# A change to a kernel

A Trainium2 kernel in raw Bass. Each change is traced through the code before it is run; then its result is given, and at the end why.

## The inputs

From the reference program:

~~~python
D_MODEL = 1024
BATCH = 1
SEQ = 512
DEPTH = 1
HEAD_DIM = 64
ROPE_THETA = 10000.0
NORM_EPS = 1e-6
NEG = -1e30
NSA_HEADS = 12
NSA_KV_GROUPS = 3
NSA_HPG = NSA_HEADS // NSA_KV_GROUPS
CMP_BLOCK = 32
CMP_STRIDE = 16
CMP_HIDDEN = 256
SLC_BLOCK = 64
SLC_TOPK = 16
WIN_SIZE = 512
SLC_Q_BLOCK = 64
WIN_Q_BLOCK = 128
DIL_PAIRS = ((128, 1), (512, 4), (2048, 16))
DIL_GROUPS = len(DIL_PAIRS)
DIL_HPG = 4
DIL_HEADS = DIL_GROUPS * DIL_HPG
DIL_NKEYS = max(w // d + 1 for w, d in DIL_PAIRS)
DIL_Q_BLOCK = 128
D_FF = 4 * D_MODEL
Q_A_COLS = NSA_HEADS * HEAD_DIM
KV_A_COLS = NSA_KV_GROUPS * HEAD_DIM
GATE_A_COLS = 3 * NSA_HEADS
QKV_B_COLS = DIL_HEADS * HEAD_DIM
IN_SIZES = (Q_A_COLS, KV_A_COLS, KV_A_COLS, KV_A_COLS, KV_A_COLS, KV_A_COLS, KV_A_COLS,
            GATE_A_COLS, QKV_B_COLS, QKV_B_COLS, QKV_B_COLS, D_MODEL, D_MODEL)
IN_COLS = sum(IN_SIZES)
SPLIT_POINTS = tuple(int(c) for c in np.cumsum(IN_SIZES)[:-1])
DEPTH_2 = 2
DIFF_HEADS = 4
SB_HEADS = 8
def setup_inputs(seed=0):
    out = dict(first_inputs(seed))
    for name, value in second_inputs(seed + 1).items():
        if name != "x":
            out[name + "_2"] = value
    return out
def setup_inputs(seed=0):
    import zlib
    import numpy as np
    out = dict(_drawn_inputs(seed))
    spreads = {}
    factors = {'norm1_g': 8.0,
     'q_norm_a': 8.0,
     'k_norm_cmp': 8.0,
     'k_norm_slc': 8.0,
     'k_norm_win': 8.0,
     'cmp_k_pos': 4.713,
     'q_norm_b': 8.0,
     'k_norm_b': 8.0,
     'norm2_g': 2.931,
     'norm_attn_2': 4.731,
     'b_gate_2': 8.0,
     'diff_lambda_2': 5.814,
     'diff_subln_2': 29.142,
     'norm_ffn_2': 4.293,
     'norm_final_2': 7.961}
    for name, (base, spread) in spreads.items():
        noise = np.random.default_rng([zlib.crc32(name.encode()), seed]).standard_normal(out[name].shape)
        drawn = base * np.exp(spread * noise) if base else spread * noise
        out[name] = __import__('jax').numpy.asarray(drawn.astype(out[name].dtype))
    for name, factor in factors.items():
        out[name] = (out[name] * factor).astype(out[name].dtype)
    return out
~~~

## The kernel

This version passes the check below. Parts that the changes do not touch are left out, as marked.

~~~python
from contextlib import ExitStack
import concourse.bass as bass
from concourse import mybir
F32 = mybir.dt.float32
F32R = mybir.dt.float32r
BF16 = mybir.dt.bfloat16
ALU = mybir.AluOpType
ACT = mybir.ActivationFunctionType
AX_X = mybir.AxisListType.X
P = 128
S = 512
D = 1024
QT = S // P
KT = D // P
HD = 64
HALF = HD // 2
EPS = 1e-6
BANK = 512
NEG = -1e30
CMP_HEADS = 4
# ... lines 21 to 24 left out
CMP_N, CMP_PAD, CMP_STRIDE, CMP_LEN = 31, 32, 16, 32
# ... lines 26 to 28 left out
RAW_RING, SPLIT_RING = 2, 3
# ... lines 30 to 34 left out
C_COS, C_SIN, C_COSC, C_SINC, C_VALID, C_ID = 0, 256, 512, 576, 640, 641
C_ALL = C_ID + P
M_ALL = N_MASK * P + QT * CMP_PAD
# ... lines 38 to 40 left out
        self.kts = max(p[5] + p[2] for p in pieces)
        self.width = max(p[6] + p[4] for p in pieces)
class Panel:
    def __init__(self, blocks, width, kts=None, rope=None, turn=False, twice=False, query=False, dest=None, tile0=0,
                 col=0, src=None, up=False, group=0, tiles=0, split_at=None):
        self.blocks, self.width, self.kts = blocks, width, kts
        self.rope, self.turn, self.twice, self.query = rope, turn, twice, query
        self.dest, self.tile0, self.col, self.src = dest, tile0, col, src
        self.up, self.group, self.tiles, self.split_at = up, group, tiles, split_at
def panel(pieces, kts=KT, row=0, **what):
# ... lines 51 to 53 left out
        at, ps = 0, []
# ... lines 55 to 59 left out
    return Panel(blocks, at, kts=kts, **what)
# ... lines 61 to 64 left out
    first = [
        ("norm", [], dict(gain="norm1")),
        ("proj", [
            panel([(w, qa, 512)], rope=G_QA, dest="qa", tile0=0, query=True),
            panel([(w, qa + 512, 256)], rope=G_QA, dest="qa", tile0=4, query=True),
            panel([(w, ks, 192)], rope=G_KS, dest="ks", tile0=0, twice=True),
# ... lines 71 to 77 left out
        ("turn", [], dict(src="y_nsa", tiles=6, tile0=0)),
# ... lines 79 to 84 left out
        ("turn", [], dict(src="y_dil", tiles=2, tile0=6)),
# ... lines 86 to 94 left out
    layer = [
        ("norm", [], dict(gain="norm_attn")),
        ("proj", [
            panel([(w, 0, 512)], rope=-1, dest="dq", tile0=0, query=True),
            panel([(w, 512, 512)], rope=-1, dest="dk", tile0=0),
            panel([(w, 1024, 512)], dest="dv", col=0)], dict(who="diff")),
        ("attend", [], dict(who="diff")),
        ("subln", [], {}),
        ("turn", [], dict(src="y_diff", tiles=4, tile0=0, gain="subln")),
# ... lines 104 to 108 left out
        ("turn", [], dict(src="y_diff", tiles=4, tile0=4)),
# ... lines 110 to 116 left out
    for kind, panels, how in first + layer:
# ... lines 118 to 120 left out
        for g, kts in enumerate(how["groups"]):
# ... lines 122 to 131 left out
def attention_units(who):
    units, sets = [], 0
    for i in range(QT):
# ... lines 135 to 147 left out
        if who == "dil":
            for h0 in range(0, DIL_HPG, 2):
                for g in range(DIL_GROUPS):
                    for hh in range(2):
                        j0 = max(0, i - 1) if g == 0 else 0
                        off, own = ((BAND, CAUSAL), (MOD4, MOD4C), (MOD16, MOD16C))[g]
                        units.append(dict(i=i, h=g * DIL_HPG + h0 + hh, br=g, set=sets, slot=g * 2 + hh, size=6, vd=HD,
                                          head0=h0, width=(i + 1 - j0) * P, j0=j0, nj=i + 1 - j0,
                                          masks=[((j - j0) * P, own if j == i else off) for j in range(j0, i + 1)]))
# ... lines 157 to 180 left out
def build(nc, A, out):
    first, layer = make_plan()
    stages = first + layer
# ... lines 184 to 189 stand in the diff
            for b in p.blocks:
                b.raw = len(blocks)
                b.spl, b.direct = n_split, n_direct
                if b.split:
                    n_split += 1
                else:
                    n_direct += 1
                blocks.append(b)
        last = n == len(first) - 1 or n == len(stages) - 1 or stages[n + 1][0] == "compress"
        how["spl_ahead"] = n_split + (0 if last else SPLIT_RING)
    per_layer_blocks = len(blocks) - layer_block0
    assert per_layer_blocks % (RAW_RING * SPLIT_RING) == 0 and len(first) > 0
    def adds(stage):
# ... lines 203 to 209 stand in the diff
            ropes = [p for p in panels if p.rope is not None]
            turns = [p for p in panels if p.rope is not None or p.turn]
            tiles = sum(turn_tiles(p) for p in turns)
            normed = [p for p in ropes if p.rope >= 0]
            a.update(staged=QT * len(panels), squares=len(normed), mean=len(normed), root=len(normed),
                     scaled=len(ropes), crossed=len(ropes), roped=len(ropes), turned_ps=tiles, turned=tiles)
# ... lines 216 to 244 left out
        spl = sum(b.split for p in panels for b in p.blocks)
        a.update(split_blocks=spl)
# ... lines 247 to 249 left out
    total, per_layer = {}, {}
    for n, st in enumerate(stages):
# ... lines 252 to 256 left out
    def value(st, name, n, loop):
        v = st[2]["base"].get(name, 0) + n
        return v if loop is None else v + loop * per_layer[name]
    with ExitStack() as ctx:
        def sb(name, shape, dt=F32, scope=ctx):
            return scope.enter_context(nc.sbuf_tensor(name, shape, dt))
        def sem(name):
            return ctx.enter_context(nc.semaphore(name))
        x_sb = sb("x_sb", [P, QT, D])
# ... lines 266 to 269 left out
        tables = sb("tables", [P, C_ALL])
        masks = sb("masks", [P, M_ALL], BF16)
        ident_b = sb("ident_b", [P, P], BF16)
        gains = sb("gains", [P, 6, HD])
        gcos, gsin = sb("gcos", [P, QT, HD]), sb("gsin", [P, QT, HD])
        small = sb("small", [P, 192])
        gcol = sb("gcol", [P, 4, KT])
        bgate = sb("bgate", [P, 2 * KT])
        sub_col = sb("sub_col", [P, 4])
# ... lines 279 to 284 left out
        ident = tables[:, C_ID:C_ID + P]
        def four(t):
            return [t[:, n, :] for n in range(4)]
        with ExitStack() as r:
            m_hi, m_lo = sb("m_hi", [P, KT, S], F32R, r), sb("m_lo", [P, KT, S], F32R, r)
        with ExitStack() as r:
# ... lines 291 to 299 stand in the diff
        with ExitStack() as r:
            sb("m_hi_six", [P, 6, S], F32, r)
            dil_pT = sb("dil_pT", [P, 2, BANK], F32, r)
# ... lines 303 to 339 left out
            stage_two = two_bufs[0]
        with ExitStack() as r:
            gate_T = sb("gate_T", [P, 16, S], F32, r)
# ... lines 343 to 358 stand in the diff
                 "acted out_ready cmp_den").split()
        sm = {n: sem(n) for n in names}
        sm["stage_end"] = stage_end
        sm["direct_used"] = direct_used
        stored = sem("stored")
        block = ctx.enter_context(nc.Block())
        def staging(st):
            return dict(nsa=(stage_s, stage_t, stage_u), dil=stage_dil, diff=(stage_s, stage_t, stage_u),
                        stick=(None, None, stage_two))[st[2]["who"]]
        def of_blocks(n, scale, loop):
            return n * scale if loop is None else n * scale + loop * (per_layer_blocks * scale)
        def view(ring, slot, b):
            return ring[:, slot, 0:b.kts * b.width].rearrange("p (k n) -> p k n", k=b.kts)
# ... lines 372 to 383 left out
        class Splitter:
            def __init__(self, eng, which):
                self.eng, self.which, self.next = eng, which, 0
            def upto(self, st, n, loop):
                while self.next < min(n, st[2]["spl_ahead"]):
                    b = split_list[self.next]
                    slot = b.spl % SPLIT_RING
                    n_el = b.kts * b.width
                    if self.which == "hi":
                        self.eng.wait_ge(landed[b.raw % RAW_RING], landing(b, loop))
                        if b.spl >= SPLIT_RING:
                            self.eng.wait_ge(products, of_blocks(b.spl - SPLIT_RING + 1, 4, loop))
                        nc.scalar.activation(w_hi[:, slot, 0:n_el], raw[:, b.raw % RAW_RING, 0:n_el],
                                             ACT.Copy).then_inc(w_hi_ready, 1)
                    else:
                        self.eng.wait_ge(w_hi_ready, of_blocks(b.spl + 1, 1, loop))
                        nc.vector.tensor_tensor(w_lo[:, slot, 0:n_el], raw[:, b.raw % RAW_RING, 0:n_el],
                                                w_hi[:, slot, 0:n_el].bitcast(F32),
                                                ALU.subtract).then_inc(w_lo_ready, 1)
                    self.next += 1
        def last_block(p):
            return p.blocks[-1].spl
        def bank_count(p, q, loop):
            n = 4 * last_block(p) + q + 1
# ... lines 408 to 415 stand in the diff
            return (lambda t: sub_col[:, 1:2]) if st[2].get("gain") == "subln" else None
        def bufs(who):
            return dict(nsa=nsa_bufs, dil=dil_bufs, diff=two_bufs, stick=two_bufs)[who]
        def evac(eng, st, loop, units, t, pT, copy, args, name):
            u = units[t]
            eng.wait_ge(sm["probs_turned"], value(st, "probs_turned", t + 1, loop))
            if t >= 4:
                eng.wait_ge(sm["outs"], value(st, "outs", t - 3, loop))
            n = slice(0, u["nj"] * P)
# ... lines 425 to 431 stand in the diff
                    if prev is not None and prev.split:
                        sp.wait_ge(w_lo_ready, of_blocks(prev.spl + 1, 1, loop))
                    elif prev is not None:
                        sp.wait_ge(direct_used, prev.direct + 1)
                    dst = raw[:, b.raw % RAW_RING, 0:b.kts * b.width].rearrange("p (k n) -> p k n", k=b.kts)
# ... lines 437 to 442 left out
            with sp.Fori(0, LAYERS) as loop:
                loads(blocks[layer_block0:], loop)
            sp.wait_ge(stored, 16 * QT)
        @block.scalar
# ... lines 447 to 459 stand in the diff
                    nc.scalar.activation(hi[:, tile0 + t, :], ps[t % 8][:, :], ACT.Copy,
                                         scale=1.0 if gain is None else gain(t)).then_inc(sm["split_hi"], 1)
            def proj(st, loop):
# ... lines 463 to 466 left out
                def finish(p, tp):
                    for c in range(turn_tiles(p)):
                        act.wait_ge(sm["turned_ps"], value(st, "turned_ps", tp + c + 1, loop))
# ... lines 470 to 479 left out
                for k, p in enumerate(panels):
# ... lines 481 to 486 left out
                        act.wait_ge(sm["turned_ps"], value(st, "turned_ps", tp + turn_tiles(pending), loop))
                    for i in range(QT):
                        act.wait_ge(products, bank_count(p, i, loop))
                        b = ps[p.set + i]
                        if p.dest == "nsa_v":
                            nc.scalar.activation(v_nsa[:, i, :], b[:, 0:384], ACT.Copy)
                            ins = nc.scalar.activation(g_nsa[:, i, :], b[:, 384:420], ACT.Sigmoid)
# ... lines 494 to 509 left out
                    if roped:
                        n_roped += 1
                        if p.rope >= 0:
# ... lines 513 to 515 left out
                            nc.scalar.activation(small[:, 32:32 + n], small[:, 0:n], ACT.Sqrt).then_inc(sm["root"], 1)
# ... lines 517 to 520 left out
            def compress(st, loop):
# ... lines 522 to 525 left out
                for n in range(CMP_HEADS):
                    r = slice(n * CMP_PAD, (n + 1) * CMP_PAD)
                    ins = nc.scalar.activation(vc[r, :, n, :], ps[5][r, 0:192].rearrange("p (g d) -> p g d", g=3),
                                               ACT.Copy)
                ins.then_inc(sm["cmp_v"], 1)
                act.wait_ge(sm["mean"], value(st, "mean", 1, loop))
                nc.scalar.activation(small[0:96, 1:2], small[0:96, 1:2], ACT.Sqrt).then_inc(sm["root"], 1)
                act.wait_ge(sm["turned_ps"], value(st, "turned_ps", 1, loop))
                for n in range(2):
                    r = slice(n * HD, (n + 1) * HD)
                    ins = nc.scalar.activation(kc_T[r, :, n, :],
                                               ps[6][r, 0:96].rearrange("p (g c) -> p g c", g=3), ACT.Copy)
                ins.then_inc(sm["turned"], 1)
            def attend(st, loop):
                who = st[2]["who"]
# ... lines 541 to 546 stand in the diff
                    if s < len(units):
                        u = units[s]
                        W, o = u["width"], u["set"]
                        src = ps[s % 4][:, 0:W]
# ... lines 551 to 563 left out
                        else:
                            if u["slot"] == 0 and u["before"] is not None:
                                act.wait_ge(sm["combined"], value(st, "combined", u["before"] + 1, loop))
                            act.wait_ge(sm["negmax"], value(st, "negmax", s + 1, loop))
                            nc.scalar.activation(probs[:, s % 4, 0:W], src, ACT.Exp,
                                                 bias=negmax_t[:, u["place"], u["slot"]:u["slot"] + 1],
                                                 accum_out=den_t[:, u["place"], u["slot"]:u["slot"] + 1]
# ... lines 571 to 598 left out
            def add(st, loop):
                for p in st[1]:
                    spl.upto(st, last_block(p) + SPLIT_RING, loop)
            def ffn(st, loop):
                gated = st[2]["gated"]
                m = 0
                for k, p in enumerate(st[1]):
# ... lines 606 to 608 left out
                    for q in range(p.tiles + 1):
# ... lines 610 to 616 left out
                        if q >= 1:
                            t = m + q - 1
                            act.wait_ge(sm["mixed"], value(st, "mixed", t + 1, loop))
                            nc.scalar.activation(m_hi[:, p.tile0 + q - 1, :], hid_m[:, t % 2, :],
                                                 ACT.Copy).then_inc(sm["split_hi"], 1)
                    m += p.tiles
            def stage(st, loop):
                kind = st[0]
                if kind == "norm":
                    norm(st, loop)
                    turn(st, loop, h_hi, KT, 0, lambda t: gain_col(st)[:, t:t + 1])
                elif kind == "turn":
                    turn(st, loop, m_hi, st[2]["tiles"], st[2]["tile0"], turn_gain(st))
# ... lines 630 to 654 stand in the diff
        @block.gpsimd
        def _(pool):
            def proj(st, loop):
                stage_s, stage_t, stage_u = staging(st)
                n_sq = n_rope = staged = 0
                for k, p in enumerate(st[1]):
# ... lines 661 to 668 left out
                    if p.rope >= 0:
                        n_sq += 1
                        nc.gpsimd.tensor_tensor(stage_t[:, :, 0:p.width], stage_s[:, :, 0:p.width],
                                                stage_s[:, :, 0:p.width], ALU.mult).then_inc(sm["squares"], 1)
                    n_rope += 1
                    pool.wait_ge(sm["scaled"], value(st, "scaled", n_rope, loop))
# ... lines 675 to 681 left out
            def attend(st, loop):
                units, _ = attention_units("stick")
                probs = bufs("stick")[0]
                for s, u in enumerate(units):
                    W = u["width"]
# ... lines 687 to 689 left out
            def mix(st, loop):
                for t in range(8):
                    pool.wait_ge(sm["parts"], value(st, "parts", t + 1, loop))
                    nc.gpsimd.tensor_tensor(part_a[:, t % 2, :], part_a[:, t % 2, :], part_b[:, t % 2, :],
                                            ALU.add).then_inc(sm["mixed"], 1)
                    pool.wait_ge(sm["split_hi"], value(st, "split_hi", t + 1, loop))
                    nc.gpsimd.tensor_tensor(h_lo[:, t, :], part_a[:, t % 2, :], h_hi[:, t, :].bitcast(F32),
                                            ALU.subtract).then_inc(sm["split_lo"], 1)
            def ffn(st, loop):
                t = 0
                for p in st[1]:
                    if not p.up:
                        continue
                    for q in range(p.tiles):
                        pool.wait_ge(sm["split_hi"], value(st, "split_hi", t + 1, loop))
                        nc.gpsimd.tensor_tensor(m_lo[:, p.tile0 + q, :], hid_m[:, t % 2, :],
                                                m_hi[:, p.tile0 + q, :].bitcast(F32),
                                                ALU.subtract).then_inc(sm["split_lo"], 1)
                        t += 1
            def stage(st, loop):
                f = dict(proj=proj, attend=attend, mix=mix, ffn=ffn).get(st[0])
                if f and not (st[0] == "attend" and st[2]["who"] != "stick") and not (st[0] == "proj" and st[2]["who"] == "stick"):
                    f(st, loop)
                    pool.drain().then_inc(stage_end, 1)
# ... lines 714 to 739 stand in the diff
                               A["lam_inits"][bass.ds(loop, 1)].to_broadcast([P, 2])).then_inc(col_in, 16)
                pool.dma_start(lam_in[:, :],
                               A["diff_lambda_2"][bass.ds(loop, 1)].rearrange("a r d -> a (r d)").to_broadcast(
                                   [P, 4 * HD])).then_inc(col_in, 16)
                for st in layer:
                    stage(st, loop)
            pool.dma_start(g_final[:, :], A["norm_final_2"].unsqueeze(0).to_broadcast([P, D])).then_inc(consts_in, 16)
        @block.vector
        def _(dve):
            spl = Splitter(dve, "lo")
            def turn(st, loop, hi, lo, tiles, tile0, gain):
                for t in range(tiles):
                    dve.wait_ge(sm["split_hi"], value(st, "split_hi", t + 1, loop))
                    nc.vector.scalar_tensor_tensor(lo[:, tile0 + t, :], ps[t % 8][:, :],
                                                   1.0 if gain is None else gain(t),
# ... lines 755 to 773 stand in the diff
                for k, p in enumerate(st[1]):
                    spl.upto(st, last_block(p) + SPLIT_RING, loop)
                    staged += QT
                    if p.rope is None:
                        if p.turn:
# ... lines 779 to 817 left out
                        dve.sem_inc(sm["scaled"], 1)
# ... lines 819 to 823 left out
                        dve.wait_ge(sm["turned_ps"], value(st, "turned_ps", tiles, loop))
# ... lines 825 to 880 left out
            def combine(st, loop, who, u, half):
# ... lines 882 to 954 left out
                nc.vector.tensor_tensor(y, y, parts[:, 256:384], ALU.add)
            def attend(st, loop):
                who = st[2]["who"]
                units, sets = attention_units(who)
                pT = bufs(who)[1]
# ... lines 960 to 965 stand in the diff
                    dve.drain()
                    nc.vector.tensor_reduce(small[:, 0:2], prod, AX_X, ALU.add).then_inc(sm["lam_dots"], 1)
                    dve.wait_ge(sm["lam_exps"], value(st, "lam_exps", 1, loop))
                    nc.vector.tensor_tensor(sub_col[:, 3:4], small[:, 3:4], small[:, 2:3], ALU.subtract)
# ... lines 970 to 1032 left out
            def mix(st, loop):
                for k, p in enumerate(st[1]):
                    spl.upto(st, last_block(p) + SPLIT_RING, loop)
                    dve.wait_ge(products, bank_count(p, 3, loop))
                    for q in range(2):
                        t = 2 * k + q
                        if t >= 2:
                            dve.wait_ge(sm["split_lo"], value(st, "split_lo", t - 1, loop))
                        nc.vector.tensor_tensor(part_a[:, t % 2, :], ps[bank_set(k) + q][:, :], gate_T[:, t, :],
                                                ALU.mult)
                        nc.vector.tensor_tensor(part_b[:, t % 2, :], ps[bank_set(k) + 2 + q][:, :],
                                                gate_T[:, 8 + t, :], ALU.mult).then_inc(sm["parts"], 1)
            def add_panel(st, k, p, loop):
                for i in range(QT):
                    dve.wait_ge(products, bank_count(p, i, loop))
                    xs = x_sb[:, i, p.col:p.col + BANK]
                    nc.vector.tensor_tensor(xs, xs, ps[bank_set(k) + i][:, :], ALU.add).then_inc(sm["added"], 1)
            def add(st, loop):
                for k, p in enumerate(st[1]):
                    spl.upto(st, last_block(p) + SPLIT_RING, loop)
                    add_panel(st, k, p, loop)
            def ffn(st, loop):
                gated = st[2]["gated"]
                m = 0
# ... lines 1057 to 1064 stand in the diff
                        dve.wait_ge(products, bank_count(p, 3, loop))
                    for q in range(p.tiles):
                        t = m + q
                        if t >= 2:
                            dve.wait_ge(sm["split_lo"], value(st, "split_lo", t - 1, loop))
# ... lines 1070 to 1080 left out
            def stage(st, loop):
                kind = st[0]
                if kind == "norm":
                    norm(st, loop)
                    turn(st, loop, h_hi, h_lo, KT, 0, lambda t: gain_col(st)[:, t:t + 1])
                elif kind == "turn":
                    turn(st, loop, m_hi, m_lo, st[2]["tiles"], st[2]["tile0"], turn_gain(st))
# ... lines 1088 to 1116 stand in the diff
            def turn(st, loop, src, tiles):
                for t in range(tiles):
# ... lines 1119 to 1128 stand in the diff
                for q in range(outs):
                    for k in range(b.kts):
                        kt = k_at + k
# ... lines 1132 to 1136 left out
                        else:
                            o = ps[base + q][:, :]
                            ops = ((hi[:, k, n], x_hi[:, kt, :]), (hi[:, k, n], x_lo[:, kt, :]),
                                   (lo[:, k, n], x_hi[:, kt, :]))
                        for e, (l, r) in enumerate(ops):
# ... lines 1142 to 1150 stand in the diff
            def proj(st, loop):
                stage_s, stage_t, stage_u = staging(st)
                tiles, staged, ropes, pending = 0, 0, 0, None
                released = {}
                def turn_panel(p):
# ... lines 1156 to 1160 left out
                    for c in range(turn_tiles(p)):
                        if c >= 4:
                            pe.wait_ge(sm["turned"], value(st, "turned", tiles - 3, loop))
                        for i in range(QT):
                            src = stage_u[:, i, c * P:(c + 1) * P]
                            ins = nc.tensor.transpose(ps[p.set + c % 4][:, i * P:(i + 1) * P], src, ident)
                        ins.then_inc(sm["turned_ps"], 1)
# ... lines 1168 to 1309 left out
            def mix(st, loop):
                for k, p in enumerate(st[1]):
# ... lines 1312 to 1314 left out
                    for b in p.blocks:
# ... lines 1316 to 1318 left out
                        parts = [(0, 0, cut), (2, cut, KT)]
                        parts = [(o, max(a, k_at), min(e, k_at + b.kts), a, e) for o, a, e in parts]
                        parts = [x for x in parts if x[1] < x[2]]
                        for o, ka, kb, a, e in parts:
                            for q in range(2):
                                n = slice(q * P, (q + 1) * P)
                                for kt in range(ka, kb):
# ... lines 1326 to 1328 left out
                                    for m, (l, r) in enumerate(ops):
                                        ins = nc.tensor.matmul(ps[base + o + q][:, :], l, r,
                                                               start=(kt == a and m == 0),
                                                               stop=(kt == e - 1 and m == 2))
                                ins.then_inc(products, 4 // (2 * len(parts)))
                        k_at += b.kts
            def add(st, loop):
                for k, p in enumerate(st[1]):
                    gemm(st, p, bank_set(k), h_hi, h_lo, True, loop)
            def ffn(st, loop):
                done = {"up": 0, "down": 0}
                readers = []
                for k, p in enumerate(st[1]):
                    if k >= 2:
                        pe.wait_ge(sm[readers[k - 2][0]], value(st, *readers[k - 2], loop))
                    if p.up:
                        done["up"] += p.tiles
# ... lines 1346 to 1359 stand in the diff
                    dict(proj=proj, compress=compress, attend=attend, gates=gates, mix=mix, add=add,
                         ffn=ffn)[kind](st, loop)
                if kind == "subln":
# ... lines 1363 to 1371 stand in the diff
                for st in layer:
                    stage(st, loop)
def shape_tables():
# ... lines 1375 to 1381 left out
    tables = np.zeros((P, C_ALL), np.float32)
# ... lines 1383 to 1387 left out
    tables[0:96, C_COSC:C_COSC + HD] = np.tile(c, (3, 1))
    tables[0:96, C_SINC:C_SINC + HD] = np.tile(s, (3, 1))
# ... lines 1390 to 1397 left out
    masks = np.concatenate([np.where(m, 0.0, NEG) for m in seen], 1).astype(np.float32)
# ... lines 1399 to 1401 left out
    return dict(tables=tables, masks=masks, lam_inits=lam)
# ... lines 1403 to 1417 left out
~~~

## The check

Each version is built for the chip and then run in the instruction-level simulator with its race detector on. The run must end, and the outputs must be finite and agree with the reference within bounds. A version can fail by a data race, a semaphore race, a deadlock, NaN or inf, wrong values, a read of memory that it has not written, or a refusal by the build. The simulator fills memory that was never written with NaN and refuses most reads of bytes that still belong to an earlier tile. The race detector takes semaphore waits and drains, with what follows from them, as order. Queue order serves between TensorE's matmuls and transposes, except in the row-tile case below; on another engine it does not order a compute instruction's write after an earlier compute instruction's read, whatever the distance. It also counts as data races, when nothing orders them, two engines on one PSUM bank and 32-partition quadrant, reads included; two matmuls from different row tiles of one tiling mode into one bank and quadrant; and two Pool instructions in which different Q7 cores both read or both write the same 16 partitions, the cores being counted from each operand's start partition. A wait on an engine's compute instruction covers its earlier compute instructions. Most reads of SBUF or PSUM bytes last written under another tensor's name are refused, padding included.

## Change 1, to the kernel above

~~~diff
--- before.py
+++ after.py
@@ -184,6 +184,7 @@
     blocks, n_split, n_direct = [], 0, 0
     layer_block0 = None
     for n, (kind, panels, how) in enumerate(stages):
+        how["follows"] = stages[n - 1][0] if n else None
         if n == len(first):
             layer_block0 = len(blocks)
         for p in panels:
@@ -203,7 +204,7 @@
         kind, panels, how = stage
         a = dict(stage_end=4)
         if kind == "norm":
-            a.update(squares=QT, mean=1, root=1, scaled=QT, turned_ps=KT, split_hi=KT, split_lo=KT)
+            a.update(squares=QT, mean=QT, root=QT, scaled=QT, turned_ps=KT, split_hi=KT, split_lo=KT)
         if kind == "turn":
             a.update(turned_ps=how["tiles"], split_hi=how["tiles"], split_lo=how["tiles"])
         if kind == "proj":
@@ -291,9 +292,6 @@
             stage_s, stage_t = sb("stage_s", [P, QT, BANK], F32, r), sb("stage_t", [P, QT, BANK], F32, r)
             stage_u = sb("stage_u", [P, QT, BANK], F32, r)
         with ExitStack() as r:
-            h_nat = sb("h_nat", [P, QT, D], F32, r)
-            square_junk = sb("square_junk", [P, D], F32, r)
-        with ExitStack() as r:
             nsa_bufs = (sb("nsa_probs", [P, 4, BANK], F32, r), four(sb("nsa_pT", [P, 4, BANK], F32, r)),
                         sb("nsa_parts", [P, 512], F32, r))
             cmp_x = sb("cmp_x", [P, NSA_GROUPS, P], F32, r)
@@ -343,16 +341,17 @@
             part_a, part_b = sb("part_a", [P, 2, S], F32, r), sb("part_b", [P, 2, S], F32, r)
         with ExitStack() as r:
             act_out, hid_m = sb("act_out", [P, 2, S], F32, r), sb("hid_m", [P, 2, S], F32, r)
+            square_junk, root_diag = sb("square_junk", [P, D], F32, r), sb("root_diag", [P, QT, P], F32, r)
             g_final, out_sb = sb("g_final", [P, D], F32, r), sb("out_sb", [P, QT, D], F32, r)
         with ExitStack() as r:
             mask_f = sb("mask_f", [P, M_ALL], F32, r)
         ps = [ctx.enter_context(nc.psum_tensor(f"bank{b}", [P, BANK], F32)) for b in range(8)]
-        x_in, consts_in, col_in = sem("x_in"), sem("consts_in"), sem("col_in")
+        x_in, consts_in, more_in, gain_in, col_in = (sem("x_in"), sem("consts_in"), sem("more_in"), sem("gain_in"),
+                                                     sem("col_in"))
         landed = [sem(f"landed{i}") for i in range(RAW_RING)]
         w_hi_ready, w_lo_ready, products, direct_used = (sem("w_hi_ready"), sem("w_lo_ready"), sem("products"),
                                                          sem("direct_used"))
         stage_end = sem("stage_end")
-        setup = sem("setup")
         names = ("squares mean root scaled turned_ps turned split_hi split_lo staged crossed roped hidden_ps hidden "
                  "gate_arg gate_sig cmp_ps cmp_v cmp_bias scores probs probs_turned pT_act pT_dve outs combined "
                  "stick_scan stick_weights negmax lse_gap lse_exp lam_dots lam_exps gated parts mixed added "
@@ -408,8 +407,7 @@
             return n if loop is None else n + loop * (4 * per_layer_blocks)
         def bank_set(k):
             return 4 * (k % 2)
-        CONST_LOADS = 14
-        LAYER_LOADS = 6
+        CONST_LOADS, MORE_LOADS, LAYER_LOADS = 2, 12, 5
         def gain_col(st):
             return gcol[:, dict(norm1=0, norm2=1, norm_attn=2, norm_ffn=3)[st[2]["gain"]], :]
         def turn_gain(st):
@@ -425,7 +423,8 @@
             copy(pT[t % 4][:, n], ps[4 + t % 2][:, n], *args).then_inc(sm[name], 1)
         @block.sync
         def _(sp):
-            sp.dma_start(x_sb[:, :, :], A["x"][0].rearrange("(i p) n -> p i n", p=P)).then_inc(x_in, 16)
+            for i in range(QT):
+                sp.dma_start(x_sb[:, i, :], A["x"][0, i * P:(i + 1) * P, :]).then_inc(x_in, 16)
             def loads(bs, loop):
                 for b in bs:
                     prev = blocks[b.raw - RAW_RING] if b.raw >= RAW_RING else None
@@ -447,13 +446,25 @@
         def _(act):
             spl = Splitter(act, "hi")
             def norm(st, loop):
-                for i in range(QT):
+                for i in range(QT + 1):
+                    if i < QT:
+                        if st is first[0]:
+                            act.wait_ge(x_in, 16 * (i + 1))
+                        else:
+                            act.wait_ge(sm["added"], value(st, "added", i + 1 - QT, loop))
+                        if i:
+                            act.wait_ge(sm["squares"], value(st, "squares", i, loop))
+                        nc.scalar.activation(square_junk[:, :], x_sb[:, i, :], ACT.Square,
+                                             accum_out=small[:, i:i + 1]).then_inc(sm["squares"], 1)
                     if i:
-                        act.wait_ge(sm["squares"], value(st, "squares", i, loop))
-                    nc.scalar.activation(square_junk[:, :], x_sb[:, i, :], ACT.Square,
-                                         accum_out=small[:, i:i + 1]).then_inc(sm["squares"], 1)
-                act.wait_ge(sm["mean"], value(st, "mean", 1, loop))
-                nc.scalar.activation(small[:, 4:8], small[:, 4:8], ACT.Sqrt).then_inc(sm["root"], 1)
+                        act.wait_ge(sm["mean"], value(st, "mean", i, loop))
+                        nc.scalar.activation(small[:, 3 + i:4 + i], small[:, 3 + i:4 + i],
+                                             ACT.Sqrt).then_inc(sm["root"], 1)
+                spl.upto(st, st[2]["spl_ahead"], loop)
+                if st is first[0]:
+                    act.wait_ge(consts_in, CONST_LOADS * 16)
+                if st is layer[0]:
+                    act.wait_ge(gain_in, loop * 16 + 16)
             def turn(st, loop, hi, tiles, tile0, gain):
                 for t in range(tiles):
                     act.wait_ge(sm["turned_ps"], value(st, "turned_ps", t + 1, loop))
@@ -541,6 +552,7 @@
                 units, sets = attention_units(who)
                 probs, pT, parts = bufs(who)
                 if who == "diff":
+                    act.wait_ge(col_in, loop * (16 * LAYER_LOADS) + 16 * LAYER_LOADS)
                     act.wait_ge(sm["lam_dots"], value(st, "lam_dots", 1, loop))
                     nc.scalar.activation(small[:, 2:4], small[:, 0:2], ACT.Exp).then_inc(sm["lam_exps"], 1)
                 for s in range(len(units) + LAG_OUT):
@@ -630,25 +642,28 @@
                 else:
                     dict(proj=proj, compress=compress, attend=attend, subln=subln, gates=gates, mix=mix, add=add,
                          ffn=ffn)[kind](st, loop)
+                act.drain().then_inc(stage_end, 1)
                 spl.upto(st, st[2]["spl_ahead"], loop)
-                act.drain().then_inc(stage_end, 1)
-                act.wait_ge(sm["stage_end"], value(st, "stage_end", 4, loop))
-            act.wait_ge(x_in, 16)
-            act.wait_ge(consts_in, CONST_LOADS * 16)
-            act.wait_ge(setup, 1)
+                if kind not in ("add", "ffn"):
+                    act.wait_ge(sm["stage_end"], value(st, "stage_end", 4, loop))
+            act.dma_start(tables[:, :], A["tables"]).then_inc(consts_in, 16)
+            act.dma_start(gcol[:, 0, :], A["norm1_g"][0].rearrange("(k p) -> p k", p=P),
+                          allow_slow_non_contiguous=True).then_inc(consts_in, 16)
             for st in first:
                 stage(st, None)
             with act.Fori(0, LAYERS) as loop:
-                act.wait_ge(col_in, loop * (16 * LAYER_LOADS) + 16 * LAYER_LOADS)
                 for st in layer:
                     stage(st, loop)
-            for i in range(QT):
+            for i in range(QT + 1):
+                if i < QT:
+                    act.wait_ge(sm["added"], total["added"] + per_layer["added"] + i + 1 - QT)
+                    if i:
+                        act.wait_ge(sm["squares"], total["squares"] + per_layer["squares"] + i)
+                    nc.scalar.activation(square_junk[:, :], x_sb[:, i, :], ACT.Square,
+                                         accum_out=small[:, i:i + 1]).then_inc(sm["squares"], 1)
                 if i:
-                    act.wait_ge(sm["squares"], total["squares"] + per_layer["squares"] + i)
-                nc.scalar.activation(square_junk[:, :], x_sb[:, i, :], ACT.Square,
-                                     accum_out=small[:, i:i + 1]).then_inc(sm["squares"], 1)
-            act.wait_ge(sm["mean"], total["mean"] + per_layer["mean"] + 1)
-            nc.scalar.activation(small[:, 4:8], small[:, 4:8], ACT.Sqrt).then_inc(sm["root"], 1)
+                    act.wait_ge(sm["mean"], total["mean"] + per_layer["mean"] + i)
+                    nc.scalar.activation(small[:, 3 + i:4 + i], small[:, 3 + i:4 + i], ACT.Sqrt).then_inc(sm["root"], 1)
             for i in range(QT):
                 act.wait_ge(sm["out_ready"], i + 1)
                 act.dma_start(out[0, i * P:(i + 1) * P, :], out_sb[:, i, :]).then_inc(stored, 16)
@@ -714,26 +729,25 @@
                 else:
                     pool.sem_inc(stage_end, 1)
                 pool.wait_ge(sm["stage_end"], value(st, "stage_end", 4, loop))
-            pool.dma_start(tables[:, :], A["tables"]).then_inc(consts_in, 16)
-            pool.dma_start(mask_f[:, :], A["masks"]).then_inc(consts_in, 16)
+            pool.dma_start(mask_f[:, :], A["masks"]).then_inc(more_in, 16)
             for n, g in enumerate(("q_norm_a", "k_norm_cmp", "k_norm_slc", "k_norm_win", "q_norm_b", "k_norm_b")):
-                pool.dma_start(gains[:, n, :], A[g].to_broadcast([P, HD])).then_inc(consts_in, 16)
-            for n, g in enumerate(("norm1_g", "norm2_g")):
-                pool.dma_start(gcol[:, n, :], A[g][0].rearrange("(k p) -> p k", p=P),
-                               allow_slow_non_contiguous=True).then_inc(consts_in, 16)
+                pool.dma_start(gains[:, n, :], A[g].to_broadcast([P, HD])).then_inc(more_in, 16)
+            pool.dma_start(gcol[:, 1, :], A["norm2_g"][0].rearrange("(k p) -> p k", p=P),
+                           allow_slow_non_contiguous=True).then_inc(more_in, 16)
             for n, g in enumerate(("cmp_k_pos", "cmp_v_pos")):
                 pool.dma_start(pos_col[:, n, :],
                                A[g][0].rearrange("(k l) d -> (l d) k", l=2),
-                               allow_slow_non_contiguous=True).then_inc(consts_in, 16)
+                               allow_slow_non_contiguous=True).then_inc(more_in, 16)
             for n, g in enumerate(("cmp_k_w2", "cmp_v_w2")):
                 pool.dma_start(w2_sb[:, n, :, :],
-                               A[g][0].rearrange("(k p) n -> p k n", p=P)).then_inc(consts_in, 16)
-            pool.wait_ge(consts_in, CONST_LOADS * 16)
+                               A[g][0].rearrange("(k p) n -> p k n", p=P)).then_inc(more_in, 16)
             for st in first:
                 stage(st, None)
             with pool.Fori(0, LAYERS) as loop:
-                for dst, src in ((gcol[:, 2, :], "norm_attn_2"), (gcol[:, 3, :], "norm_ffn_2"),
-                                 (bgate[:, :], "b_gate_2"), (sub_col[:, 0:1], "diff_subln_2")):
+                pool.dma_start(gcol[:, 2, :], A["norm_attn_2"][bass.ds(loop, 1)].rearrange("a (k p) -> p (a k)", p=P),
+                               allow_slow_non_contiguous=True).then_inc(gain_in, 16)
+                for dst, src in ((gcol[:, 3, :], "norm_ffn_2"), (bgate[:, :], "b_gate_2"),
+                                 (sub_col[:, 0:1], "diff_subln_2")):
                     pool.dma_start(dst, A[src][bass.ds(loop, 1)].rearrange("a (k p) -> p (a k)", p=P),
                                    allow_slow_non_contiguous=True).then_inc(col_in, 16)
                 pool.dma_start(lam_init[:, :],
@@ -755,19 +769,27 @@
                                                    hi[:, tile0 + t, :].bitcast(F32), ALU.mult,
                                                    ALU.subtract).then_inc(sm["split_lo"], 1)
             def norm(st, loop):
-                dve.wait_ge(sm["squares"], value(st, "squares", QT, loop))
-                nc.vector.tensor_scalar(small[:, 4:8], small[:, 0:4], 1.0 / D, EPS, ALU.mult,
-                                        ALU.add).then_inc(sm["mean"], 1)
-                dve.wait_ge(sm["root"], value(st, "root", 1, loop))
-                nc.vector.reciprocal(small[:, 0:4], small[:, 4:8])
-                dve.drain()
                 for i in range(QT):
-                    nc.vector.tensor_scalar(h_nat[:, i, :], x_sb[:, i, :], small[:, i:i + 1], None,
-                                            ALU.mult).then_inc(sm["scaled"], 1)
+                    a, b, c = (small[:, o + i:o + i + 1] for o in (0, 4, 8))
+                    dve.wait_ge(sm["squares"], value(st, "squares", i + 1, loop))
+                    nc.vector.tensor_scalar(b, a, 1.0 / D, EPS, ALU.mult, ALU.add).then_inc(sm["mean"], 1)
+                    dve.wait_ge(sm["root"], value(st, "root", i + 1, loop))
+                    nc.vector.reciprocal(c, b)
+                    if st is first[0] and i == 0:
+                        dve.wait_ge(consts_in, CONST_LOADS * 16)
+                    dve.drain()
+                    nc.vector.tensor_scalar(root_diag[:, i, :], ident, c, None, ALU.mult).then_inc(sm["scaled"], 1)
+                spl.upto(st, st[2]["spl_ahead"], loop)
+                if st is layer[0]:
+                    dve.wait_ge(gain_in, loop * 16 + 16)
             def proj(st, loop):
                 stage_s, stage_t, stage_u = staging(st)
                 n_root, n_rope, staged, tiles, now, prev = 0, 0, 0, 0, None, None
                 if st is first[1]:
+                    dve.wait_ge(more_in, MORE_LOADS * 16)
+                    nc.vector.tensor_copy(ident_b[:, :], ident)
+                    nc.vector.tensor_copy(masks[:, :], mask_f[:, :])
+                    dve.drain()
                     nc.vector.memset(cmp_in[:, :, S - 1:S + 16], 0.0)
                     nc.vector.memset(kc_T[:, :, :, :], 0.0)
                     nc.vector.memset(vc[:, :, :, :], 0.0)
@@ -960,6 +982,7 @@
                 for s, u in enumerate(units):
                     u["at"] = s
                 if who == "diff":
+                    dve.wait_ge(col_in, loop * (16 * LAYER_LOADS) + 16 * LAYER_LOADS)
                     lam = lam_in[:, :].rearrange("p (a b d) -> p a b d", a=2, b=2)
                     prod = bufs(who)[2][:, 0:2 * HD].rearrange("p (a d) -> p a d", a=2)
                     nc.vector.tensor_tensor(prod, lam[:, :, 0, :], lam[:, :, 1, :], ALU.mult)
@@ -1057,8 +1080,6 @@
                 for k, p in enumerate(st[1]):
                     spl.upto(st, last_block(p) + SPLIT_RING, loop)
                     if not p.up:
-                        if k and not st[1][k - 1].up and st[1][k - 1].group != p.group:
-                            pass
                         add_panel(st, k, p, loop)
                         continue
                     if gated:
@@ -1088,29 +1109,24 @@
                 else:
                     dict(proj=proj, compress=compress, attend=attend, subln=subln, gates=gates, mix=mix, add=add,
                          ffn=ffn)[kind](st, loop)
+                dve.drain().then_inc(stage_end, 1)
                 spl.upto(st, st[2]["spl_ahead"], loop)
-                dve.drain().then_inc(stage_end, 1)
                 dve.wait_ge(sm["stage_end"], value(st, "stage_end", 4, loop))
-            dve.wait_ge(x_in, 16)
-            dve.wait_ge(consts_in, CONST_LOADS * 16)
-            nc.vector.tensor_copy(ident_b[:, :], ident)
-            nc.vector.tensor_copy(masks[:, :], mask_f[:, :])
-            dve.drain().then_inc(setup, 1)
             for st in first:
                 stage(st, None)
             with dve.Fori(0, LAYERS) as loop:
-                dve.wait_ge(col_in, loop * (16 * LAYER_LOADS) + 16 * LAYER_LOADS)
                 for st in layer:
                     stage(st, loop)
-            dve.wait_ge(sm["squares"], total["squares"] + per_layer["squares"] + QT)
-            nc.vector.tensor_scalar(small[:, 4:8], small[:, 0:4], 1.0 / D, EPS, ALU.mult,
-                                    ALU.add).then_inc(sm["mean"], 1)
-            dve.wait_ge(sm["root"], total["root"] + per_layer["root"] + 1)
-            nc.vector.reciprocal(small[:, 0:4], small[:, 4:8])
-            dve.drain()
-            dve.wait_ge(consts_in, CONST_LOADS * 16 + 16)
             for i in range(QT):
-                nc.vector.scalar_tensor_tensor(out_sb[:, i, :], x_sb[:, i, :], small[:, i:i + 1], g_final[:, :],
+                a, b, c = (small[:, o + i:o + i + 1] for o in (0, 4, 8))
+                dve.wait_ge(sm["squares"], total["squares"] + per_layer["squares"] + i + 1)
+                nc.vector.tensor_scalar(b, a, 1.0 / D, EPS, ALU.mult, ALU.add).then_inc(sm["mean"], 1)
+                dve.wait_ge(sm["root"], total["root"] + per_layer["root"] + i + 1)
+                nc.vector.reciprocal(c, b)
+                if i == 0:
+                    dve.wait_ge(consts_in, CONST_LOADS * 16 + 16)
+                dve.drain()
+                nc.vector.scalar_tensor_tensor(out_sb[:, i, :], x_sb[:, i, :], c, g_final[:, :],
                                                ALU.mult, ALU.mult).then_inc(sm["out_ready"], 1)
         @block.tensor
         def _(pe):
@@ -1119,10 +1135,16 @@
                     if t >= 8:
                         pe.wait_ge(sm["split_lo"], value(st, "split_lo", t - 7, loop))
                     for i in range(QT):
-                        if st[0] == "norm" and t == 0:
-                            pe.wait_ge(sm["scaled"], value(st, "scaled", i + 1, loop))
                         ins = nc.tensor.transpose(ps[t % 8][:, i * P:(i + 1) * P], src[:, i, t * P:(t + 1) * P], ident)
                     ins.then_inc(sm["turned_ps"], 1)
+            def turn_normed(st, loop):
+                for i in range(QT):
+                    pe.wait_ge(sm["scaled"], value(st, "scaled", i + 1, loop))
+                    for t in range(KT):
+                        ins = nc.tensor.matmul(ps[t][:, i * P:(i + 1) * P], x_sb[:, i, t * P:(t + 1) * P],
+                                               root_diag[:, i, :], start=True, stop=True)
+                        if i == QT - 1:
+                            ins.then_inc(sm["turned_ps"], 1)
             def multiply(p, b, k_at, base, x_hi, x_lo, natural, loop, outs=4, width=None, begin=None, end=None, inc=1):
                 slot = b.spl % SPLIT_RING
                 hi, lo = view(w_hi, slot, b), view(w_lo, slot, b)
@@ -1142,9 +1164,15 @@
                             ins = nc.tensor.matmul(o, l, r, start=(kt == 0 and e == 0),
                                                    stop=(kt == p.kts - 1 and e == 2))
                     ins.then_inc(products, 1)
-            def gemm(st, p, base, x_hi, x_lo, natural, loop, before=None):
+            def gemm(st, p, base, x_hi, x_lo, natural, loop):
                 k_at = 0
                 for b in p.blocks:
+                    if p is st[1][0] and st[2]["follows"] in ("norm", "mix"):
+                        pe.wait_ge(sm["split_lo"], value(st, "split_lo", k_at + b.kts - KT, loop))
+                        if st[2]["follows"] == "mix":
+                            pe.wait_ge(sm["parts"], value(st, "parts", -2, loop))
+                    if st[0] == "ffn" and not p.up:
+                        pe.wait_ge(sm["split_lo"], value(st, "split_lo", p.tiles_before + k_at + b.kts, loop))
                     pe.wait_ge(w_lo_ready, of_blocks(b.spl + 1, 1, loop))
                     multiply(p, b, k_at, base, x_hi, x_lo, natural, loop)
                     k_at += b.kts
@@ -1346,14 +1374,14 @@
                         readers.append(("mixed", done["up"]))
                         gemm(st, p, bank_set(k), h_hi, h_lo, False, loop)
                     else:
-                        pe.wait_ge(sm["split_lo"], value(st, "split_lo", done["up"], loop))
+                        p.tiles_before = done["up"] - p.kts
                         done["down"] += QT
                         readers.append(("added", done["down"]))
                         gemm(st, p, bank_set(k), m_hi, m_lo, True, loop)
             def stage(st, loop):
                 kind = st[0]
                 if kind == "norm":
-                    turn(st, loop, h_nat, KT)
+                    turn_normed(st, loop)
                 elif kind == "turn":
                     turn(st, loop, dict(y_nsa=y_nsa, y_dil=y_dil, y_diff=y_two)[st[2]["src"]], st[2]["tiles"])
                 elif kind != "subln":
@@ -1363,9 +1391,8 @@
                     pe.sem_inc(stage_end, 1)
                 else:
                     pe.drain().then_inc(stage_end, 1)
-                pe.wait_ge(sm["stage_end"], value(st, "stage_end", 4, loop))
-            pe.wait_ge(consts_in, CONST_LOADS * 16)
-            pe.wait_ge(setup, 1)
+                if kind not in ("norm", "mix"):
+                    pe.wait_ge(sm["stage_end"], value(st, "stage_end", 4, loop))
             for st in first:
                 stage(st, None)
             with pe.Fori(0, LAYERS) as loop:
~~~

### Trace

1. Hunks in order.
- Plan: `how["follows"]` is added; norm's `mean` and `root` become QT = 4.
- Memory: `h_nat` goes. `square_junk` (4 KiB) and `root_diag` (2 KiB) join the scope of `act_out`, `hid_m`.
- Semaphores: `more_in` and `gain_in` are added, `setup` removed. Load counts are 2, 12 and 5.
- SP: x arrives in four DMAs, all on `x_in`.
- ScalarE: per-row norm, an early `spl.upto`, `col_in` moved to diff attend, drain before lookahead, no `stage_end` wait after add/ffn, two loads issued, a per-row final norm.
- Pool: loads move to `more_in` and `gain_in`, with no wait of its own.
- VectorE: per-row norm, `root_diag`, mask and identity copies in the first proj, moved waits.
- TensorE: `turn_normed`, finer `split_lo` waits in `gemm`, no `stage_end` wait after norm/mix.

2. Do the counts match? `more_in`: 1 mask + 6 gains + 1 gcol + 2 pos + 2 w2 = 12. `consts_in`: tables and gcol 0 = 2, and g_final later makes 48, which the last VectorE wait asks for. `col_in`: 3 + lam_init + lam_in = 5. Norm gives four increments each of squares, mean, root and scaled. All agree.

3. Row norm indices. ScalarE writes `small[:, i]`. VectorE writes 4+i. At trip i+1 ScalarE takes the root at `3 + i + 1` = 4+i, and VectorE's reciprocal goes to 8+i, then a drain. Trip 0 runs square 0; trip 1 waits squares 1, runs square 1, waits mean 1, takes root 0; trip 4 only takes root 3. VectorE at row 0 needs squares 1 and root 1. No cycle. The `square_junk` rewrite waits on its own squares count, and across norms mean 4 implies squares 4.

4. Can ScalarE enter a norm early? It waits `added` at base + i + 1 - 4. The last panel's `add_panel` adds rows 0 to 3 in order, so at base-3 row 0 is complete in both column halves. Final: total + per_layer + i - 3 follows the same formula the squares waits use. `square_junk` sits behind `act_out` and `hid_m` in one scope, so an unfinished ffn does not share it; mix scratch was closed by the `stage_end` wait ScalarE still makes after mix. That holds.

5. `turn_normed`: an F32 stationary x slice [128,128] against F32 `root_diag` [128,128] gives x.T times the diagonal, the scaled transpose. Banks 0..7, four column quarters each with start=True. The start clears bits, not data, and nothing accumulates, so the earlier quarters stay. `turned_ps` rises only at i = 3, once per bank: 8. The operands are legal.

6. TensorE leaves norm without `stage_end` and starts panel 0 in banks 0..3. The first block waits `split_lo` at base - 8 + b.kts. The block size is in left-out lines; `mix` treats a block straddling its cut, which points to 4 or more k tiles. With 4, banks 0..3 have been read by both engines. The second set, 4..7, comes after the last block's wait for all 8. After mix, `parts` at -2 means 6 of 8, covering t = 4, 5, the last readers of banks 0..3. The 8th `split_lo` implies all parts before banks 4..7. Closed as far as the block size is visible.

7. Could a `stage_end` wait be met by a runner's next increment? TensorE's proj increment needs panels that Pool and VectorE produce in proj, after their norm increments. ScalarE's next norm increment needs `turned_ps` from TensorE, which waits after add/ffn. TensorE's add needs Pool's `split_lo` and VectorE's parts; blocks past the lookahead need VectorE beyond its wait. No ambiguity is visible.

8. ffn down: `tiles_before + k_at + b.kts`, with tiles_before = done up - kts, ends at done up on the last block. The `split_lo` order is tile order, so each block's tiles are written.

9. Mask copy moved to the first proj: `mask_f` is read by VectorE while ScalarE may stage panel 0 into `stage_s`. Do they overlap? `gate_T` and `act_out` live beside `m_hi`, while `stage_s` is kept for the stages where `m_hi` is dead; so `mask_f`, placed like `act_out`, seems to lie elsewhere. The deciding allocation lines are left out. In the first norm, `square_junk` starts 8 KiB into that scope, past a mask tile of about 4 KiB. Later panels need VectorE's splitter, which follows the copy.

10. Constants: ScalarE's gain reads and VectorE's `ident` follow `consts_in` 32. TensorE comes after `scaled`. g_final's increment is issued only after Pool has passed every stage, so no 32 wait can meet it. `gain_in` at loop*16+16 has one DMA per trip, issued after Pool's `stage_end`. Closed.

11. `x_in`. SP issues, back to back with no wait:
`sp.dma_start(x_sb[:, i, :], ...).then_inc(x_in, 16)` for i = 0..3. ScalarE waits `16 * (i + 1)`, then squares row i. For i = 0 the threshold is 16 while up to 64 unit increments are on the way. Per the Trainium skill's DMA page, each DMA spreads over up to 16 engines that finish independently, and two in-flight DMAs sharing a semaphore let a later one's early completions fill the count. Concretely: engines 0..14 finish row block 0, engine 15 lags, and engine 0 finishes row block 1; x_in = 16 with the lagging partitions of `x_sb[:, 0, :]` not landed. Does anything close it? Same queue does not order completion. The old code waited `x_in, 16` for a single DMA. Later waits of 32 and 48 have the same fault; only 64 is unambiguous. TensorE's read of `x_sb` inherits the order through squares and scaled. Nothing else waits on x_in.

12. Does the rest of the kernel do such a thing? `landed` is one semaphore per raw slot, a refill waiting first on the splitter or, behind a direct block, on `direct_used`; `stored`, `more_in` and `col_in` are awaited only at full totals. The intermediate x_in thresholds are the only ones with several DMAs in flight.

13. Early `spl.upto` in norm: ScalarE splits blocks 0 and 1; block 2 needs its load, which waits w_lo of block 0. VectorE reaches its own upto after root 4, already given. It moves on.

14. Weighing: the x_in threshold is met first, in the first norm, on the first row. It is a wait different increments can satisfy, a semaphore race, with the unordered read of x as its consequence. Unseen layout (step 9) and block size (step 6) rank below. Forecast: the detector is expected to report a semaphore race on `x_in`; a pass would need it to treat same-queue DMAs as completing in order.

Verdict before the run: it fails with a semaphore race (chance of passing: 36 in 100).

### Result

The version failed with a semaphore race.

~~~text
SemaphoreRace: Activation (I-871) waits for semaphore $100 x_in >= 16, which can be met by SP (I-52) (incremented it to 16) and also by SP (I-55) (incremented it to 64): on hardware the wait may pass after either.
~~~

## Trying a fix

Step 11 found this. Activation's wait at 16 is row 0's `act.wait_ge(x_in, 16 * (i + 1))`; SP's I-52 and I-55, reaching 16 and 64, are from the unordered row loads. Each load needs its own semaphore, awaited at 16, which also cures the thresholds 32 and 48.

~~~diff
--- before.py
+++ after.py
@@ -347,6 +347,6 @@
             mask_f = sb("mask_f", [P, M_ALL], F32, r)
         ps = [ctx.enter_context(nc.psum_tensor(f"bank{b}", [P, BANK], F32)) for b in range(8)]
-        x_in, consts_in, more_in, gain_in, col_in = (sem("x_in"), sem("consts_in"), sem("more_in"), sem("gain_in"),
-                                                     sem("col_in"))
+        x_in = [sem(f"x_in{i}") for i in range(QT)]
+        consts_in, more_in, gain_in, col_in = sem("consts_in"), sem("more_in"), sem("gain_in"), sem("col_in")
         landed = [sem(f"landed{i}") for i in range(RAW_RING)]
         w_hi_ready, w_lo_ready, products, direct_used = (sem("w_hi_ready"), sem("w_lo_ready"), sem("products"),
@@ -425,5 +425,5 @@
         def _(sp):
             for i in range(QT):
-                sp.dma_start(x_sb[:, i, :], A["x"][0, i * P:(i + 1) * P, :]).then_inc(x_in, 16)
+                sp.dma_start(x_sb[:, i, :], A["x"][0, i * P:(i + 1) * P, :]).then_inc(x_in[i], 16)
             def loads(bs, loop):
                 for b in bs:
@@ -450,5 +450,5 @@
                     if i < QT:
                         if st is first[0]:
-                            act.wait_ge(x_in, 16 * (i + 1))
+                            act.wait_ge(x_in[i], 16)
                         else:
                             act.wait_ge(sm["added"], value(st, "added", i + 1 - QT, loop))
~~~

Each `x_in[i]` receives one DMA's 16 increments, so no other load can meet its wait, and the row order of the norm stays. The cost is three more semaphores, which should fit unless left-out lines hold many; a left-out use of `x_in` would break the build. A second fault may have been hidden: the early `stage_end` departures, the place of `mask_f` and the block size behind the bank reuse rest partly on unseen lines. Passing is likelier than not. Chance of passing: 77 in 100.

The patched version stopped with an error in the simulator.

~~~text
RuntimeError: Attempt to update semaphore #104 consts_in in software dma but it must start at 0 and instead its value is 32
~~~

### A second try, on top of the first

The `x_in` race is no longer reported; another fault that it hid now shows. The message says that a software DMA tried to update `consts_in` when it stood at 32 instead of 0. Change 1 moved the two loads of `tables` and `gcol[:, 0, :]` to `act.dma_start`, so 2 * 16 = 32 comes from Activation. Pool's load of `g_final`, still marked `.then_inc(consts_in, 16)`, is now Pool's first use of that semaphore. Before, Pool issued all 14 earlier loads on it, starting from 0. The repair must give `g_final` a semaphore whose DMA updates all come from Pool. `more_in` serves: Pool starts it at 0, twelve loads make 192, and `g_final` makes 208, which VectorE's last wait must ask for. `gain_in` and `col_in` are printed with Pool loads only.

~~~diff
--- before.py
+++ after.py
@@ -758,5 +758,5 @@
                 for st in layer:
                     stage(st, loop)
-            pool.dma_start(g_final[:, :], A["norm_final_2"].unsqueeze(0).to_broadcast([P, D])).then_inc(consts_in, 16)
+            pool.dma_start(g_final[:, :], A["norm_final_2"].unsqueeze(0).to_broadcast([P, D])).then_inc(more_in, 16)
         @block.vector
         def _(dve):
@@ -1125,5 +1125,5 @@
                 nc.vector.reciprocal(c, b)
                 if i == 0:
-                    dve.wait_ge(consts_in, CONST_LOADS * 16 + 16)
+                    dve.wait_ge(more_in, MORE_LOADS * 16 + 16)
                 dve.drain()
                 nc.vector.scalar_tensor_tensor(out_sb[:, i, :], x_sb[:, i, :], c, g_final[:, :],
~~~

Pool alone now raises `more_in`, from 0 to 192 and then 208. The wait at 192 stands in the first `proj`, and Pool issues `g_final` only after later `stage_end` waits that need VectorE past it, so the new increment cannot meet that wait. `consts_in` ends at 32, as its other waits ask. The run apparently reached Pool's last load, which speaks against a deadlock in the stages; a race or wrong value in the final norm remains possible. Chance of passing: 80 in 100.

The patched version passed the check.

The run confirms both repairs together, though not on a chip: each `x_in[i]` counts one load, and `consts_in` and `more_in` now have one issuer each. Row-by-row start and the split of the constants remain; the printed lines show no other place to mend. "VectorE's last wait must ask for" is wrong: rows 1 to 3 of the final norm still wait on `squares` and `root` after the `g_final` wait. "The repair must give" is too strict: the message asks only that the semaphore be 0 when a software DMA first updates it, so a Pool-only semaphore is one way to meet it.

## Why change 1 failed

Two rules decide the case. A DMA's up to 16 engines finish independently, so two DMAs in flight on one semaphore can fill each other's count, as the Trainium skill's DMA page says. Fifteen increments from row block 0 and one from row block 1 already meet the first wait.

The same page asks that a semaphore be dedicated to its DMAs and be 0 at its first DMA use. The second run shows the simulator asking for 0 at the first software DMA, the kind that Pool issues, although Activation's loads had used `consts_in` from 0. The total that VectorE awaited was right, but the issuers were mixed.

A chip can be harmed by the first fault: `ACT.Square` could read partitions of `x_sb[:, 0, :]` that have not landed, giving a wrong row norm (not run). The runs do not show what the second fault would do on a chip.

The original kernel was protected by a single x load awaited at its full 16, and by Pool issuing every printed load on `consts_in`.

The trace in hindsight. The forecast was right for the first failure, by the real cause, and step 11 decided it. The trace missed the second. Step 2 counted `consts_in` up to 48 and concluded "All agree", and step 10 ordered the increment of `g_final` after the other waits. The arithmetic and that order hold, but neither step asked which engine issues each DMA on the semaphore. Step 2's "last VectorE wait" is also wrong, since later rows of the final norm still wait.

Step 6 guessed the block size, and step 9 rested on left-out layout and on a mask tile of "about 4 KiB". The patched version keeps `turn_normed`, the finer `split_lo` waits and the moved mask copy, and it passed. That supports them together with the rest, without proving the guessed sizes.

To carry over. When one load is split into several DMAs so that a consumer can start on the first piece, check whether they share a semaphore while in flight. If they do, an intermediate threshold on it proves no particular piece has landed, even when one queue issued them all. When loads move to another engine, check also which engines' DMAs still share each semaphore: a matching total is not enough.
